# A change to a kernel

A Trainium2 kernel in raw Bass. Each change is traced through the code before it is run; then its result is given, and at the end why.

## The inputs

From the reference program:

~~~python
D_MODEL = 2048
BATCH = 1
SEQ = 256
DEPTH = 2
GRID_W = 64
CTX_LEN = 256
D_MIX = D_MODEL
D_CONV = D_MIX // 4
D_LRU = D_MIX // 4
HEAD_DIM = 128
N_Q_HEADS = (D_MIX // 2) // HEAD_DIM
N_KV_HEADS = 2
GQA_GROUP = N_Q_HEADS // N_KV_HEADS
D_ATTN = N_Q_HEADS * HEAD_DIM
D_KV = N_KV_HEADS * HEAD_DIM
CONV_WIDTH = 31
LRU_CONV_WIDTH = 4
LRU_BLOCKS = 8
LRU_BLOCK = D_LRU // LRU_BLOCKS
LRU_C = 8.0
WINDOW = 128
Q_BLOCK = 128
ROPE_BASE = 10000.0
EPS = 1e-6
OFF_LRU_X = 0
OFF_K = OFF_LRU_X + D_LRU
OFF_V = OFF_K + D_KV
OFF_MEM_END = OFF_V + D_KV
OFF_CONV_GLU = OFF_MEM_END
OFF_CONV_GATE = OFF_CONV_GLU + 2 * D_CONV
OFF_LRU_GATE = OFF_CONV_GATE + D_CONV
OFF_Q = OFF_LRU_GATE + D_LRU
OFF_ATTN_GATE = OFF_Q + D_ATTN
D_IN = OFF_ATTN_GATE + D_ATTN
kernel_name = "hybrid_conv_rglru_swa_prefix_dit"
_drawn_inputs = setup_inputs
def setup_inputs(seed: int = 0) -> dict:
    key = jax.random.key(seed)
    ks = jax.random.split(key, 24)
    f32 = jnp.float32
    def nrm(k, shape, s):
        return jax.random.normal(k, shape, f32) * s
    a0 = jax.random.uniform(ks[20], (DEPTH, 2, D_LRU), f32, 0.9, 0.999)
    return {
        "x": nrm(ks[0], (BATCH, SEQ, D_MODEL), 1.0),
        "c": nrm(ks[1], (BATCH, D_MODEL), 1.0),
        "ctx": nrm(ks[2], (BATCH, CTX_LEN, D_MODEL), 1.0),
        "c_ctx": nrm(ks[3], (D_MODEL,), 1.0),
        "norm_g": 1.0 + nrm(ks[4], (DEPTH, D_MODEL), 0.02),
        "w_ada": nrm(ks[5], (DEPTH, D_MODEL, 3 * D_MODEL), 0.5 * D_MODEL ** -0.5),
        "b_ada": nrm(ks[6], (DEPTH, 3 * D_MODEL), 0.02),
        "w_in": nrm(ks[7], (DEPTH, D_MODEL, D_IN), D_MODEL ** -0.5),
        "dw_w": nrm(ks[8], (DEPTH, CONV_WIDTH, D_CONV), CONV_WIDTH ** -0.5),
        "dw_b": nrm(ks[9], (DEPTH, D_CONV), 0.02),
        "ln_g": 1.0 + nrm(ks[10], (DEPTH, D_CONV), 0.02),
        "ln_b": nrm(ks[11], (DEPTH, D_CONV), 0.02),
        "pw_w": nrm(ks[12], (DEPTH, D_CONV, D_CONV), D_CONV ** -0.5),
        "pw_b": nrm(ks[13], (DEPTH, D_CONV), 0.02),
        "lru_conv_w": nrm(ks[14], (DEPTH, 2, LRU_CONV_WIDTH, D_LRU), LRU_CONV_WIDTH ** -0.5),
        "lru_conv_b": nrm(ks[15], (DEPTH, 2, D_LRU), 0.02),
        "lru_w_r": nrm(ks[16], (DEPTH, 2, LRU_BLOCKS, LRU_BLOCK, LRU_BLOCK), LRU_BLOCK ** -0.5),
        "lru_b_r": nrm(ks[17], (DEPTH, 2, D_LRU), 0.02),
        "lru_w_i": nrm(ks[18], (DEPTH, 2, LRU_BLOCKS, LRU_BLOCK, LRU_BLOCK), LRU_BLOCK ** -0.5),
        "lru_b_i": nrm(ks[19], (DEPTH, 2, D_LRU), 0.02),
        "lru_lam": jnp.log(a0) - jnp.log1p(-a0),
        "attn_sink": nrm(ks[21], (DEPTH, N_Q_HEADS), 1.0),
        "w_out": nrm(ks[22], (DEPTH, D_MIX, D_MODEL), D_MIX ** -0.5),
        "final_g": 1.0 + nrm(ks[23], (D_MODEL,), 0.02),
    }
def setup_inputs(seed=0):
    import zlib
    import numpy as np
    out = dict(_drawn_inputs(seed))
    spreads = {}
    factors = {'ctx': 2.679,
     'norm_g': 8.0,
     'b_ada': 3.052,
     'dw_b': 8.0,
     'ln_g': 8.0,
     'ln_b': 8.0,
     'pw_b': 8.0,
     'lru_conv_b': 5.924,
     'lru_b_r': 8.0,
     'lru_b_i': 8.0,
     'attn_sink': 8.0,
     'final_g': 2.881}
    for name, (base, spread) in spreads.items():
        noise = np.random.default_rng([zlib.crc32(name.encode()), seed]).standard_normal(out[name].shape)
        drawn = base * np.exp(spread * noise) if base else spread * noise
        out[name] = __import__('jax').numpy.asarray(drawn.astype(out[name].dtype))
    for name, factor in factors.items():
        out[name] = (out[name] * factor).astype(out[name].dtype)
    return out
~~~

## The kernel

This version passes the check below. Parts that the changes do not touch are left out, as marked.

~~~python
from contextlib import ExitStack
import numpy as np
import concourse.bass as bass
from concourse import mybir
F32 = mybir.dt.float32
F32R = mybir.dt.float32r
ACT = mybir.ActivationFunctionType
ALU = mybir.AluOpType
AX = mybir.AxisListType
P = 128
D = 2048
DT = D // P
LAT, CTX = 256, 256
TOK = LAT + CTX
LAYERS = 2
HD = 128
HEADS, KV_HEADS, GROUP = 8, 2, 4
SCALE = HD ** -0.5
QB = 128
# ... lines 20 to 24 left out
ADA_KINDS = 3
SHIFT, SCL, GATE = range(3)
# ... lines 27 to 33 left out
BLOCKS = [[("x", t) for t in range(CT)] + first + REST for first in (KV + GLU, GLU + KV)]
NB = len(BLOCKS[0])
B_OUT = NB - DT
B_Q = BLOCKS[0].index(("q", 0))
# ... lines 38 to 40 left out
SIDE = 4
QT = DT // 4
CK = 2
CHUNKS = DT // CK
FRONT = 4
# ... lines 46 to 52 stand in the diff
LRU_TAPS = [[7, 8, 10, 12], [4, 6, 9, 11]]
LRU_MM = [[8, 10, 12, 14], [6, 9, 11, 13]]
LRU_ROOT = [[9, 11, 13, 15], [7, 10, 12, 14]]
LRU_SCAN = [[10, 12, 14, 16], [8, 11, 13, 15]]
CONV_AT = [12, 8]
CONV_TAPS = [[4, 3, 2, 3, 3, 4, 3, 3, 3, 3, 4, 3, 3, 3, 3, 3, 3, 3, 3, 3],
             [1, 1, 2, 0, 6, 7, 6, 5, 1, 2, 3, 2, 1, 3, 2, 4, 4, 1, 2, 3, 3, 3]]
LN_SUM, LN_VAR, LN_ACT = [32, 31], [33, 33], [34, 34]
PW_AT = 35
LAST_GROUPS = [22, 25, 29, 32]
GATE1_AT = 39
SCALE_ON_DVE = {36: [4], 37: [5], 42: [6], 43: [7], 44: [8], 45: [9], 46: [10], 47: [11], 48: [12],
                49: [13], 50: [14], 51: [15]}
SCALE_RING = 39
SCALE_SUM = NB - 4
TP_LAG = [1, 2]
KV_SPLIT = 18
SPLIT = (0,)
ROW_GATES = (0,)
ROPE_AT = [{9: 4, 10: 5, 17: 16, 18: 17, 19: 18, 20: 19, 25: 24, 26: 25, 27: 26, 28: 27},
           {13: 12, 14: 13, 17: 16, 18: 17, 19: 18, 20: 19, 25: 24, 26: 25, 27: 26, 28: 27}]
def groups(l):
    if l == 0:
        out, s = {}, 22
        for kv in range(KV_HEADS):
            for ctx in (False, True):
                for qb in range(2):
                    out[s] = (kv, qb, ctx)
                    s += 2
        return out
    return {s: (kv, qb, False) for s, (kv, qb) in zip(LAST_GROUPS, ((0, 0), (0, 1), (1, 0), (1, 1)))}
# ... lines 84 to 128 left out
def stream():
    plan, gates = ada_plan(), gate1_plan()
    s = []
    for g in range(GROUPS):
        first, chunks = ada0(g), [("chunk", c) for c in group_chunks(g)]
# ... lines 134 to 153 left out
class Counts:
# ... lines 155 to 162 left out
    def up(self, name, *key, by=1):
        s = self.sem(name)
        self.n[name] += by
        self.marks[(name, *key)] = self.n[name]
        return s, by
    def at(self, name, *key):
        return self.sem(name), self.known[(name, *key)] if self.known else 1
    def ago(self, name, n=0):
        return self.sem(name), self.n[name] - n
def program(nc, io, known):
    ctx = ExitStack()
    with ctx:
        def sb(name, shape, dt=F32):
            return ctx.enter_context(nc.sbuf_tensor(name, shape, dt))
        def both(name, shape):
            base = nc.sbuf_base
            return sb(name, shape), nc.alloc_sbuf_tensor_at(name + "_r", shape, F32R, offset=base)
        def pb(name, shape):
            return ctx.enter_context(nc.psum_tensor(name, shape, F32))
        NRAW = 3
        GLU_SLOT, Q_SLOTS, KV_SLOT, BD_SLOT = NRAW, (NRAW + 1, NRAW + 2), NRAW + 3, NRAW + 4
        ADA0_SLOTS, CHUNK_SLOTS = (*range(NRAW), GLU_SLOT, KV_SLOT, BD_SLOT), Q_SLOTS
        parts = sb("h_parts", [P, 2, DT, TOK], F32R)
        hh, hl = parts[:, 0, :, :], parts[:, 1, :, :]
        Y = sb("Y", [P, DT, TOK])
        raw = sb("raw", [P, NRAW, DT * P])
        wh = sb("w_hi", [P, 4, DT // 2 * P], F32R)
        wl = sb("w_lo", [P, 4, DT // 2 * P], F32R)
        T, TR = both("T", [P, 8, TOK])
        glu = sb("glu", [P, CT, 2, PAD + LAT + PAD])
        qreg = sb("qreg", [P, HEADS * TOK])
# ... lines 194 to 196 left out
        tbuf = sb("tbuf", [P, TOK])
        lnr = sb("lnr", [P, TOK])
        cstat = sb("cstat", [P, c_at(DT - 1) + 32])
        adasb = lnr
        small = sb("small", [P, N_SMALL])
        der = sb("der", [P, LAYERS * (2 * 2 * CT + 2 * CT + HEADS)])
        ada = sb("ada", [P, LAYERS, 2, ADA_KINDS * DT])
        A = sb("A", [P, LAYERS, 2, DT])
        st = sb("stats", [P, 6, 4])
# ... lines 206 to 212 left out
        psS = pb("psum_scores", [P, 4, TOK])
# ... lines 214 to 220 left out
        at = {}
# ... lines 222 to 238 left out
        s4n, s4 = cut(LAYERS * 2 * CT), cut(LAYERS * 2 * CT)
        lnhg, lnhb = cut(LAYERS * CT), cut(LAYERS * CT)
        nsink = cut(LAYERS * HEADS)
        C = Counts(nc, ctx, known)
        STREAM = stream()
        where = {s: i for i, s in enumerate(STREAM)}
        PLAN, GATES = ada_plan(), gate1_plan()
        GLOB = LAYERS * NB
        opened = where["w", OPEN[0]]
        beside_ring = [k for b, tiles in SCALE_ON_DVE.items() if b > SCALE_RING for k in tiles]
        SLOT, n, ringed = [], 0, 0
        for i, item in enumerate(STREAM):
            if item[0] == "scale" and item[1] in beside_ring:
                SLOT.append((GLU_SLOT, BD_SLOT)[beside_ring.index(item[1]) % 2])
            elif i >= opened:
                SLOT.append(ringed % NRAW)
                ringed += 1
            elif item[0] == "chunk":
                SLOT.append(CHUNK_SLOTS[item[1] % 2])
            else:
                SLOT.append(ADA0_SLOTS[n % len(ADA0_SLOTS)])
                n += 1
        def arrived(item):
            i = where[item]
            return C.sem(f"raw{SLOT[i]}"), 16 * SLOT[:i + 1].count(SLOT[i])
        def slot(i):
            if SLOT[i] < NRAW:
                return raw[:, SLOT[i], :]
            if SLOT[i] == GLU_SLOT:
                return glu[:, :, :, :].rearrange("p t s w -> p (t s w)")[:, 0:DT * P]
            if SLOT[i] == KV_SLOT:
# ... lines 270 to 306 left out
        def bank(gb):
            l, b = divmod(gb, NB)
            if 6 <= b < OPEN[l]:
                return psM[:, :]
            return psS[:, b - 2, :] if 2 <= b < OPEN[l] else pB[gb % 2][:, :]
        def k_tile(b, i):
            return (i + CT) % DT if b >= B_OUT else i
        def y_parts(l):
            return slice(0, TOK) if l == 0 else slice(LAT, TOK)
        def y_at(l, b):
            if l == 0:
                return [CT - 1] if b == B_OUT else []
            if b == B_OUT:
                return list(range(CT))
            if l and b in (B_OUT - 3, B_OUT - 2):
                half = (DT - CT) // 2
                return list(range(CT + (b - B_OUT + 3) * half, CT + (b - B_OUT + 4) * half))
            return []
        def done_before(l, b):
            last = PLAN.get(b - 1, []) if l == 0 else PLAN[NB] if b == OPEN[l] else []
            return [a[:2] for a in last if a[2] == DT - 1]
        def apart(l, b):
            return l == 1 and B_OUT <= b < NB - 1
        def width(l, b):
            return TOK if l == 0 or BLOCKS[l][b][0] in BOTH else LAT
        def scale_part(i):
            return qreg[:, i * DT * P:(i + 1) * DT * P]
        def Yv(l, m):
            return Y[:, m, :] if l == 0 else Y[:, m, LAT:TOK]
        def segs(ap):
            return ap.rearrange("p (s t) -> p s t", t=LAT)
# ... lines 338 to 341 left out
        def final_parts():
            return [(sum(FINAL[:i]), n) for i, n in enumerate(FINAL)]
# ... lines 344 to 355 left out
        def conv_taps(l, b):
# ... lines 357 to 360 left out
            first = sum(plan[:b - CONV_AT[l]])
# ... lines 362 to 374 left out
        def _(sp):
            sp.dma_start(small[:, 0:N_FIRST], io["small"][:, 0:N_FIRST]).then_inc(*C.up("small_in", by=16))
# ... lines 377 to 379 left out
            sp.dma_start(T[:, 5, 0:3 * P], io["exact"]).then_inc(*C.up("exact_in", by=16))
            def gate_weights(l):
                sp.wait_ge(*(C.at("bd_zero", l) if l not in ROW_GATES else used(last_of(BD_SLOT))))
                for g in range(2):
                    for j in range(2):
                        side, part = (64 * (g ^ j), 0) if l in ROW_GATES else (64 * j, g)
                        sp.dma_start(bd[64 * j:64 * j + 64, part, :, side:side + 64],
                                     io["lru_w"][l, g, j]).then_inc(*C.up("bd_in", l, g, j, by=16))
            def residual(m):
                if m < 2:
                    sp.wait_ge(*C.at("att_out", 0, max(groups(0))))
                else:
                    sp.wait_ge(*C.at("evac_dve", B_OUT + m - 2))
                sp.dma_start(T[:, m % 2, :], io["xT"][:, m, :]).then_inc(*C.up(f"xs{m % 2}", m, by=16))
            def turn(l, s):
# ... lines 395 to 398 left out
                sp.wait_ge(*C.at("evac_act", l * NB + b))
                if n >= 2:
                    sp.wait_ge(*C.at("rope", l, *BLOCKS[l][order[n - 2]]))
                elif l:
                    sp.wait_ge(*C.at("ln_n", 0, CT - 1))
                    sp.wait_ge(*C.at("ada_tp", 1, GATE))
                if l == 0:
                    for step, items in PLAN.items():
                        for rows in items:
                            if step < s and rows[2] == DT - 1:
                                sp.wait_ge(*C.at("ada_tp", *rows[:2]))
# ... lines 410 to 415 left out
            for i, item in enumerate(STREAM):
                freed = None
                if SLOT[i] in SLOT[:i]:
                    freed = i - 1 - SLOT[:i][::-1].index(SLOT[i])
                    sp.wait_ge(*used(freed))
# ... lines 421 to 426 left out
                elif item[0] == "chunk":
                    src = io["w_blocks"][0:OPEN[0], :, item[1] * CK * P:(item[1] + 1) * CK * P].rearrange("b p c -> p b c")
                    dst = dst[:, 0:OPEN[0] * CK * P].rearrange("p (b c) -> p b c", b=OPEN[0])
                elif item[0] == "open":
# ... lines 431 to 433 left out
                elif item[0] == "ada0":
                    kind, c, g = item[1:]
                    k0, n = group_k(c)
                    rows, cols, at0 = D // n, n * P, kind * D + k0 * P
                    src = io["w_ada"][0, g * rows:(g + 1) * rows, at0:at0 + cols].rearrange("(j p) c -> p j c", p=P)
                    dst = dst.rearrange("p (j c) -> p j c", c=cols)
                elif item[0] == "pw":
                    src = io["pw"][item[1]]
                elif item[0] == "gate":
                    src = io["w_ada"][1, item[1] * P:(item[1] + 1) * P, GATE * D:(GATE + 1) * D]
                elif item[0] == "scale":
                    if item[1] == beside_ring[0]:
                        sp.wait_ge(*C.at("evac_dve", BLOCKS[0].index(("cg", CT - 1))))
                    elif item[1] == beside_ring[1]:
                        sp.wait_ge(*C.at("pv", 0, max(groups(0))))
                    src = io["w_ada"][1, item[1] * P:(item[1] + 1) * P, SCL * D:(SCL + 1) * D]
                else:
                    l, kind, k = item[1:]
                    src = io["w_ada"][l, k * P:(k + 1) * P, kind * D:(kind + 1) * D]
                sp.dma_start(dst, src).then_inc(C.sem(f"raw{SLOT[i]}"), 16)
                if item == ("chunk", 1):
                    sp.dma_start(small[:, N_FIRST:N_SMALL], io["small"][:, N_FIRST:N_SMALL]
                                 ).then_inc(*C.up("later_in", by=16))
                if item == ("w", OPEN[0] + 1):
                    gate_weights(0)
                if head and not head[0]:
                    turn(*head)
                if item == ("open", 0):
                    gate_weights(1)
                if item[0] == "w" and 0 <= item[1] - B_OUT - 2 < DT - 2:
# ... lines 464 to 470 stand in the diff
        @block.gpsimd
        def _(pool):
            nc.gpsimd.memset(cstat[:, :], 0.0).then_inc(*C.up("cstat_zero"))
            nc.gpsimd.memset(eps[:, :], EPS).then_inc(*C.up("eps_set"))
            nc.gpsimd.memset(pick[:, :], 0.0).then_inc(*C.up("pick_zero"))
            pool.wait_ge(*C.at("pick_zero"))
            nc.gpsimd.memset(pick[:, 32:33], 1.0).then_inc(*C.up("pick_set"))
            for l in range(LAYERS):
                if l:
                    pool.wait_ge(*C.at("scale_acc", beside_ring[-1 - len(beside_ring) % 2], 1))
                    nc.gpsimd.memset(bd[:, :, :, :], 0.0).then_inc(*C.up("bd_zero", l))
                else:
                    for slot_of_q in Q_SLOTS:
                        pool.wait_ge(*used(last_of(slot_of_q)))
                if l:
                    pool.wait_ge(*C.at("ada_mm", 1, SCL, DT - 1))
                nc.gpsimd.memset(lrux[:, :, :, :], 0.0).then_inc(*C.up("lrux_zero", l))
# ... lines 488 to 493 stand in the diff
            def ada_mm(l, kind, k):
                pe.wait_ge(*arrived(("ada", l, kind, k)))
                w = raw_of(("ada", l, kind, k))
                if k == 0:
                    pe.wait_ge(*(C.at("ada_out", *before(l, kind)) if (l, kind) != (0, GATE) else C.at("ada0_sum", SHIFT, GROUPS - 1)))
                for j in range(4):
                    last = mm(psA[32 * j:32 * j + 32, :], cstat[:, c_at(k):c_at(k) + 32], w[:, j * TOK:(j + 1) * TOK],
                              start=(k == 0), stop=(k == DT - 1), tile_position=(0, 32 * j))
                last.then_inc(*C.up("ada_mm", l, kind, k))
            def scale_sum():
                pe.wait_ge(*C.at("pick_set"))
                pe.wait_ge(*C.at("scale_acc", DT - 1, 1))
                for i in range(2):
                    for j in range(4):
                        last = mm(psA[32 * j:32 * j + 32, :], pick[:, 32 - i:64 - i], scale_part(i)[:, j * TOK:(j + 1) * TOK],
                                  start=False, stop=(i == 1), tile_position=(0, 32 * j))
                last.then_inc(*C.up("ada_mm", 1, SCL, DT - 1))
            def gate_sum():
                pe.wait_ge(*C.at("ada_out", 1, SCL))
                pe.wait_ge(*C.at("gate_acc", DT - 1))
                for j in range(4):
                    last = mm(psA[32 * j:32 * j + 32, :], ones[:, 0:32], kv[:, j * TOK:(j + 1) * TOK],
                              start=True, stop=True, tile_position=(0, 32 * j))
                last.then_inc(*C.up("ada_mm", 1, GATE, DT - 1))
# ... lines 518 to 520 left out
            def ada_tp(l, kind):
                pe.wait_ge(*C.at("ada_rows", l, kind))
                for j in range(4):
                    last = nc.tensor.transpose(psA[:, j * P:(j + 1) * P], adasb[:, j * P:(j + 1) * P], ident)
                last.then_inc(*C.up("ada_tp", l, kind))
            def ada0_mm(kind, c, g):
# ... lines 527 to 531 left out
                for r in range(4):
                    j = 2 * (4 * g + r) if tiles == CK else 4 * g + r
                    o = c_at(j) - (4 if kind == SHIFT else 0)
                    last = mm(psA[32 * r:32 * r + 32, :], cstat[:, o:o + 32], w[:, r * TOK:(r + 1) * TOK],
                              start=(kind == SCL and g == 0), stop=(kind == SHIFT and g == tiles - 1),
                              tile_position=(0, 32 * r))
                last.then_inc(*C.up("ada0_mm", kind, c, g))
            def ada0_tp(c):
                pe.wait_ge(*C.at("ada0_rows", c))
                for j in range(4):
                    last = nc.tensor.transpose(psA[:, j * P:(j + 1) * P], T[:, 6, j * P:(j + 1) * P], ident)
                last.then_inc(*C.up("ada0_tp", c))
            def rms_mm(l):
                n = TOK if l < LAYERS else LAT
                if l == 0:
                    pe.wait_ge(*C.at("rms_add", l, DT - 1))
                    mm(psS[:, 0, 0:n], ones, T[:, 4, 0:n], start=True, stop=True).then_inc(*C.up("rms_mm", l))
# ... lines 549 to 561 left out
            def mm_group(g):
                step = 0
                tp, steps = beside(g)
                for c, front in [(c, front) for c in group_chunks(g) for front in (True, False)]:
                    u = chunk_unit(c, front)
                    pe.wait_ge(*C.at("lo", u))
                    for i in range(CK):
# ... lines 569 to 571 left out
                        for n, b in enumerate(chunk_blocks(front)):
                            if k == 0 and b == 2:
                                pe.wait_ge(*C.at("rms_std", 0))
                            ps = bank(b)
                            at = (n * CK + i) * P
                            hi, lo = wh[:, u % 4, at:at + P], wl[:, u % 4, at:at + P]
                            mm(ps, hi, hh[:, k, :], start=(k == 0), stop=False)
                            mm(ps, hi, hl[:, k, :], start=False, stop=False)
                            last = mm(ps, lo, hh[:, k, :], start=False, stop=(k == DT - 1))
# ... lines 581 to 589 left out
            def quarter_products(quarter, pair, i, t=slice(0, TOK)):
                k = quarter * QT + i
                u = quarter_unit(quarter, pair)
                for c, b in enumerate((2 * pair, 2 * pair + 1)):
                    ps = bank(NB + b)
                    at = (c * QT + i) * P
                    hi, lo = wh[:, u % 4, at:at + P], wl[:, u % 4, at:at + P]
                    mm(ps[:, t], hi, hh[:, k, t], start=(k == 0 and t.start == 0), stop=False)
                    mm(ps[:, t], hi, hl[:, k, t], start=False, stop=False)
                    last = mm(ps[:, t], lo, hh[:, k, t], start=False, stop=(k == DT - 1))
                if i == QT - 1 and t.stop == TOK:
                    last.then_inc(*C.up("mm", u))
            def mm_first_quarter():
                for pair in range(SIDE // 2):
                    pe.wait_ge(*C.at("lo", quarter_unit(0, pair)))
                for b in range(2):
                    pe.wait_ge(*released(NB + b - 2))
                for s in range(2):
                    for i in range(QT):
                        pe.wait_ge(*C.at("h_lo", 1, i, s))
# ... lines 610 to 613 left out
            def mm_quarter(quarter, pair):
                pe.wait_ge(*C.at("lo", quarter_unit(quarter, pair)))
                for i in range(QT):
                    if pair == 0:
                        pe.wait_ge(*C.at("h_lo", 1, quarter * QT + i, 1))
                    quarter_products(quarter, pair, i)
            def mm_half(gb, j, s=None):
                l, b = divmod(gb, NB)
                n = width(l, b)
                ps = bank(gb)
                u = unit(l, b, j)
                pe.wait_ge(*C.at("lo", u))
                if j == 0 and b == PW_AT + 1:
                    pe.wait_ge(*C.at("pw_out", l, CT - 2))
                elif j == 0 and b >= OPEN[l] and s != 1:
                    pe.wait_ge(*released(gb - 2 if b - 2 >= OPEN[l] else l * NB + b % 2))
                slot = u % 4
                t = y_parts(l) if b >= B_OUT else slice(0, n)
                cols = slice(0, n)
                if s is not None:
                    t = cols = tokens(s)
                if s == 1 and j == 0:
                    pe.wait_ge(*C.at("evac_lat", gb))
                for i in range(DT // 2):
                    at = j * DT // 2 + i
                    k = k_tile(b, at)
                    if b == B_OUT:
                        pe.wait_ge(*C.at("y_lo", l, k))
                    hi, lo = wh[:, slot, i * P:(i + 1) * P], wl[:, slot, i * P:(i + 1) * P]
                    if apart(l, b):
                        mm(segs(ps), hi, parts[:, :, k, t], start=(at == 0), stop=(at == DT - 1))
                        last = mm(ps[:, cols], lo, hh[:, k, t], start=False, stop=(at == DT - 1), skip_group_check=True)
                        continue
                    mm(ps[:, cols], hi, hh[:, k, t], start=(at == 0), stop=False)
                    mm(ps[:, cols], hi, hl[:, k, t], start=False, stop=False)
                    last = mm(ps[:, cols], lo, hh[:, k, t], start=False, stop=(at == DT - 1))
                if s != 0:
                    last.then_inc(*C.up("mm", u))
                elif j:
                    last.then_inc(*C.up("mm_lat", gb))
# ... lines 654 to 658 left out
            def lru_mm(l, t):
# ... lines 660 to 666 left out
                for d in range(2):
                    for j in range(2):
                        if l in ROW_GATES:
                            rows = slice(64 * j, 64 * j + 64)
                            last = mm(psS[:, 2 * d + j, :], bd[rows, 0, d * CT + t, :], lru_x(t, d)[rows, :, :],
                                      start=True, stop=True, tile_position=(64 * j, 0))
                        else:
                            last = mm(psS[:, 2 * d + j, :], bd[:, j, d * CT + t, :], lru_x(t, d), start=True, stop=True)
                last.then_inc(*C.up("lru_mm", l, t))
            def scores(l, s):
# ... lines 677 to 688 left out
                if l in SPLIT:
                    k_hi, k_lo = (x[:, kv * TOK:(kv + 1) * TOK] for x in (kv_hi, kv_lo))
                    first = LAT if isctx else 0
                    for g in range(GROUP):
                        q_hi, q_lo = (TR[:, 4 + i, g * QB:(g + 1) * QB] for i in range(2))
                        ps = psS[:, g, first:TOK]
                        mm(ps, q_hi, k_hi[:, first:TOK], start=True, stop=False)
                        mm(ps, q_hi, k_lo[:, first:TOK], start=False, stop=False)
                        last = mm(ps, q_lo, k_hi[:, first:TOK], start=False, stop=isctx)
                        if not isctx:
                            far = (1 - qb) * QB
                            last = mm(psS[:, g, far:far + QB], rounded[:, 0, :], rounded[:, 1 + qb, :],
                                      start=False, stop=True)
                else:
                    t0 = (LAT if isctx else 0) + qb * QB
                    for g in range(GROUP):
                        qt = q[:, GROUP * kv + g, t0:t0 + QB]
                        if isctx:
                            last = mm(psS[:, g, LAT:TOK], qt, kT[:, kv, LAT:TOK], start=True, stop=True)
                        else:
                            mm(psS[:, g, :], qt, kT[:, kv, :], start=True, stop=False)
                            far = (1 - qb) * QB
                            last = mm(psS[:, g, far:far + QB], rounded[:, 0, :], rounded[:, 1 + qb, :],
# ... lines 712 to 714 left out
            def p_tp(l, s):
                isctx = groups(l)[s][2]
                for g in range(GROUP):
                    pe.wait_ge(*C.at("probs", l, s, g))
                    for kt in range(2 if isctx else 0, 4):
                        last = nc.tensor.transpose(psS[:, g, kt * P:(kt + 1) * P], T[:, g, kt * P:(kt + 1) * P], ident)
                    last.then_inc(*C.up("p_tp", l, s, g))
            def pv(l, s):
                kv, qb, isctx = groups(l)[s]
                if l in SPLIT:
                    pe.wait_ge(*C.at("p_lo", l, s, GROUP - 1))
                    pe.wait_ge(*C.at("kv_lo", l, 1))
                    first = 2 if isctx else 0
                    for kt in range(first, 4):
# ... lines 729 to 732 left out
                        last = mm(psS[:, 0, :], v_lo, TR[:, 4 + kt, :], start=False, stop=(kt == 3))
                else:
                    pe.wait_ge(*C.at("pT", l, s, GROUP - 1))
                    pe.wait_ge(*C.at("v_out", l, KV_HEADS - 1))
                    first = 2 if isctx else 0
                    for kt in range(first, 4):
                        last = mm(psS[:, 0, :], v[:, kt, kv * HD:(kv + 1) * HD], T[:, 4 + kt, :],
# ... lines 740 to 747 left out
            def pw_mm(l, m):
# ... lines 749 to 757 left out
                for k in range(CT):
                    if m == 0:
                        pe.wait_ge(*C.at("ln_y", l, k))
                    last = mm(pw_bank(l, m)[:, 0:n], w[:, m, k, :], Yv(l, k), start=(k == 0), stop=(k == CT - 1))
# ... lines 762 to 778 left out
            for gb in range(GLOB):
# ... lines 780 to 809 left out
                if b and BLOCKS[l][b - 1][0] == "v":
# ... lines 811 to 813 left out
                    for kt in range(4):
                        last = nc.tensor.transpose(psM[:, kt * P:(kt + 1) * P], tbuf[:, kt * P:(kt + 1) * P], ident)
# ... lines 816 to 838 left out
        def _(act):
            fn = nc.scalar.activation
            def hi(u):
                item, cols = source(u)
# ... lines 843 to 873 left out
            def scaled(m):
# ... lines 875 to 884 left out
            def rms_std(l):
# ... lines 886 to 913 left out
            def evac(gb):
# ... lines 915 to 919 left out
                ps = bank(gb)[:, 0:n]
# ... lines 921 to 989 left out
                    act.wait_ge(*C.at("pv", l, max(x for x in groups(l) if x < s)))
# ... lines 991 to 1009 left out
                    act.wait_ge(*C.at("pv", l, max(x for x in groups(l) if x < s)))
# ... lines 1011 to 1021 left out
                    act.wait_ge(*C.at("pv", l, max(x for x in groups(l) if x < s)))
# ... lines 1023 to 1050 left out
            for gb in range(GLOB):
# ... lines 1052 to 1119 left out
                if b == LN_SUM[l]:
                    for t in range(CT):
                        act.wait_ge(*C.at("ln_c", l, t))
                        fn(glu_in(l, t), segs(Yv(l, t)), ACT.Square).then_inc(*C.up("ln_sq", l, t))
# ... lines 1124 to 1136 left out
                for m in range(CT if b == PW_AT else 0):
# ... lines 1138 to 1142 left out
                    fn(glu_in(l, m), segs(pw_bank(l, m)[:, 0:n]), ACT.Identity, scale=0.5, bias=at["pw_b"][:, c:c + 1]
                       ).then_inc(*C.up("pw_out", l, m))
                if b - B_OUT >= 1 and gb != NB - 1:
                    square(l + 1, b - B_OUT - 1)
                if gb == NB - 1:
                    norm_in_halves()
                if l and b != B_OUT:
                    y_hi(l, b)
            act.wait_ge(*C.at("derived"))
            fn(tiny[:, 0, 0:1], eps[:, 0:1], ACT.Sqrt).then_inc(*C.up("root_ahead"))
# ... lines 1153 to 1158 stand in the diff
            stt = V.scalar_tensor_tensor
            def y_lo(l, b, tiles=None):
                for k in y_at(l, b) if tiles is None else tiles:
                    dve.wait_ge(*C.at("y_hi", l, k))
                    V.tensor_tensor(hl[:, k, y_parts(l)], Yv(l, k), hh[:, k, y_parts(l)].bitcast(F32), ALU.subtract
                                    ).then_inc(*C.up("y_lo", l, k))
            def lo(u):
                item, cols = source(u)
                n = cols.stop - cols.start
                dve.wait_ge(*C.at("hi", u))
                V.tensor_tensor(wl[:, u % 4, 0:n], raw_of(item)[:, cols], wh[:, u % 4, 0:n].bitcast(F32),
                                ALU.subtract).then_inc(*C.up("lo", u))
            def ada0_out(c):
# ... lines 1172 to 1175 left out
                for kind in (SCL, SHIFT):
                    parts = bass.AP(whole.tensor, whole.offset + (4 if kind == SHIFT else 0),
                                    [whole.ap[0], [1, 2], [P, n], [32, 4]] + halves)
                    V.tensor_reduce(tiny[:, 1 + kind, 0:2 * n].rearrange("p (r q) -> p r q", r=2), parts,
                                    axis=AX.XY if halves else AX.X, op=ALU.add).then_inc(*C.up("ada0_sum", kind, c))
                dve.wait_ge(*C.ago("ada0_sum"))
                for kind in (SCL, SHIFT):
                    at = kind * DT + k
                    for i in range(2):
                        V.tensor_tensor(ada[:, 0, i, at:at + n], tiny[:, 1 + kind, n * i:n * i + n], b_ada[:, 0, at:at + n],
                                        ALU.add).then_inc(*C.up("ada_out", 0, kind, c))
                dve.wait_ge(*C.ago("ada_out"))
                for i in range(2):
                    stt(A[:, 0, i, k:k + n], ada[:, 0, i, SCL * DT + k:SCL * DT + k + n], 1.0,
                        norm_g[:, 0, k:k + n], ALU.add, ALU.mult).then_inc(*C.up("A", 0, i))
                dve.wait_ge(*C.ago("A"))
            def gate_acc(k):
                w, acc = raw_of(("gate", k)), kv[:, :]
                dve.wait_ge(*arrived(("gate", k)))
                if k == 0:
                    V.tensor_scalar(acc, w, cstat[:, c_at(k):c_at(k) + 1], None, ALU.mult).then_inc(*C.up("gate_acc", k))
                else:
                    dve.wait_ge(*C.ago("gate_acc"))
                    stt(acc, w, cstat[:, c_at(k):c_at(k) + 1], acc, ALU.mult, ALU.add).then_inc(*C.up("gate_acc", k))
            def scale_acc(k):
                w = raw_of(("scale", k))
                dve.wait_ge(*arrived(("scale", k)))
                for i in range(2):
                    c = cstat[:, c_at(k) + i:c_at(k) + i + 1]
                    if k == min(min(tiles) for tiles in SCALE_ON_DVE.values()):
                        V.tensor_scalar(scale_part(i), w, c, None, ALU.mult).then_inc(*C.up("scale_acc", k, i))
                    else:
                        dve.wait_ge(*C.ago("scale_acc", 1))
                        stt(scale_part(i), w, c, scale_part(i), ALU.mult, ALU.add).then_inc(*C.up("scale_acc", k, i))
# ... lines 1210 to 1219 left out
            def ada_out(l, kind):
                dve.wait_ge(*C.at("ada_tp", l, kind))
                cols = psA[:, :].rearrange("p (q j r) -> p q j r", q=4, j=4)
# ... lines 1223 to 1243 left out
            def h_lo(l, k):
# ... lines 1245 to 1281 left out
            def rstd(l):
                n = TOK if l < LAYERS else LAT
                dve.wait_ge(*C.at("rms_std", l))
                V.reciprocal(tbuf[:, 0:n], tbuf[:, 0:n]).then_inc(*C.up("rstd", l))
                dve.wait_ge(*C.ago("rstd"))
            def h_chunk(c):
                k = c * CK
                if k:
                    dve.wait_ge(*C.at("h_lo", 0, k - 1, 1))
# ... lines 1291 to 1295 left out
            def h_quarter(quarter):
                for k in range(quarter * QT, (quarter + 1) * QT):
                    dve.wait_ge(*C.at("h_lo", 1, k - 2, 1))
# ... lines 1299 to 1309 left out
            def evac(gb):
# ... lines 1311 to 1313 left out
                ps = bank(gb)[:, 0:n]
                if kind == "a":
# ... lines 1316 to 1318 left out
                    stt(glu_in(l, i), segs(tbuf[:, 0:n]), 1.0, segs(ps), ALU.add, ALU.mult).then_inc(*C.up("evac_dve", gb))
                elif kind == "ag":
                    dve.wait_ge(*C.at("gate_tanh", gb))
                    stt(Yv(l, 8 + i), Yv(l, 8 + i), 1.0, ps, ALU.add, ALU.mult).then_inc(*C.up("evac_dve", gb))
                elif kind in ("lg", "cg"):
                    dve.wait_ge(*C.at("gate_tanh", gb))
                    stt(tbuf[:, 0:n], tbuf[:, 0:n], 1.0, ps, ALU.add, ALU.mult).then_inc(*C.up("gated", gb))
                    dve.wait_ge(*C.ago("gated"))
                    if kind == "lg":
                        stt(Yv(l, 4 + i), tbuf[:, 0:n], 0.5, Yv(l, 4 + i), ALU.mult, ALU.mult
                            ).then_inc(*C.up("evac_dve", gb))
                    else:
                        dve.wait_ge(*C.at("pw_out", l, i))
                        if i == 0:
                            dve.wait_ge(*C.at("pw_mm", l, CT - 1))
                        stt(segs(Yv(l, i)), segs(tbuf[:, 0:n]), 0.5, glu_in(l, i), ALU.mult, ALU.mult
                            ).then_inc(*C.up("evac_dve", gb))
                elif kind == "out":
                    dve.wait_ge(*C.at("mm", unit(0, gb, 1)))
                    if l == 0:
                        dve.wait_ge(*C.at(f"xs{i % 2}", i))
                    if apart(l, b):
                        stt(Y[:, i, 0:LAT], bank(gb)[:, LAT:TOK], ada[:, l, 0, GATE * DT + i:GATE * DT + i + 1],
                            Y[:, i, 0:LAT], ALU.mult, ALU.add).then_inc(*C.up("low_part", gb))
                        dve.wait_ge(*C.ago("low_part"))
                    for s in range(n // LAT):
                        w = slice(s * LAT, (s + 1) * LAT)
                        old = T[:, i % 2, w] if l == 0 else Y[:, i, w]
                        stt(Y[:, i, w], ps[:, w], ada[:, l, s, GATE * DT + i:GATE * DT + i + 1], old, ALU.mult, ALU.add
                            ).then_inc(*C.up("evac_dve", gb))
            def rope(l, b):
                kind, i = BLOCKS[l][b]
                x = rope_of(l, b)
                turned = turned_of(l, b)
                n = list(ROPE_AT[l].values()).index(b)
                dve.wait_ge(*C.at(f"turned{n % 2}", l, kind, i, P - 32))
                V.tensor_tensor(turned, turned, sin, ALU.mult).then_inc(*C.up("rope_t", l, kind, i))
                V.tensor_tensor(x, x, cos, ALU.mult).then_inc(*C.up("rope_c", l, kind, i))
                dve.wait_ge(*C.ago("rope_t"))
                dve.wait_ge(*C.ago("rope_c"))
                V.tensor_tensor(x, x, turned, ALU.add).then_inc(*C.up("rope", l, kind, i))
            def taps(l, t):
                if t == 0:
                    dve.wait_ge(*C.ago("h_lo"))
# ... lines 1363 to 1365 left out
                for k in range(LTAPS):
                    for d in range(2):
# ... lines 1368 to 1374 left out
                        else:
                            dve.wait_ge(*C.ago("taps", 1))
                            stt(out, x, lcw[:, c, k:k + 1], out, ALU.mult, ALU.add).then_inc(*C.up("taps", l, t, d))
            def lru_v(l, t):
                for d in range(2):
                    dve.wait_ge(*C.at("lru_a2", l, t, d))
                    stt(q[:, d, :], q[:, d, :], 1.0, T[:, 4 * d + 1, :], ALU.add, ALU.mult).then_inc(*C.up("lru_v", l, t, d))
# ... lines 1382 to 1385 left out
            def lru_scan(l, t):
                for d in range(2):
                    dve.wait_ge(*C.at("lru_sq", l, t, d))
                    dve.wait_ge(*C.ago("lru_g"))
                    V.tensor_tensor(T[:, 4 * d + 2, :], T[:, 4 * d + 2, :], q[:, d, :], ALU.mult
                                    ).then_inc(*C.up("lru_b", l, t, d))
                dve.wait_ge(*C.ago("lru_b", 1))
# ... lines 1393 to 1395 left out
                dve.wait_ge(*C.ago("lru_b"))
                V.tensor_tensor_scan(r[:, ::-1], T[:, 7, ::-1], T[:, 6, ::-1], 0.0, ALU.mult, ALU.add
                                     ).then_inc(*C.up("lru_scan", l, t))
                dve.wait_ge(*C.ago("lru_scan", 1))
# ... lines 1400 to 1492 left out
            for gb in range(GLOB):
# ... lines 1494 to 1568 left out
                if b == LN_SUM[l]:
                    n = width(l, b)
                    dve.wait_ge(*C.at("ln_sum", l))
                    for t in range(CT):
                        stt(Yv(l, t), psM[:, 0:n], -1.0 / (CT * P), Yv(l, t), ALU.mult, ALU.add).then_inc(*C.up("ln_c", l, t))
                    ln_add(l, "ln_var")
                if b == LN_VAR[l]:
                    n = width(l, b)
                    dve.wait_ge(*C.at("ln_std", l))
                    V.reciprocal(lnr[:, 0:n], lnr[:, 0:n]).then_inc(*C.up("ln_rstd", l))
                    dve.wait_ge(*C.ago("ln_rstd"))
                    for t in range(CT):
                        V.tensor_tensor(Yv(l, t), Yv(l, t), lnr[:, 0:n], ALU.mult).then_inc(*C.up("ln_n", l, t))
                if b == LN_ACT[l]:
                    for t in range(CT):
                        dve.wait_ge(*C.at("ln_z", l, t))
                        stt(segs(Yv(l, t)), glu_in(l, t), 1.0, segs(Yv(l, t)), ALU.add, ALU.mult).then_inc(*C.up("ln_y", l, t))
                if l and b != B_OUT:
                    y_lo(l, b)
                if b > B_OUT and gb != GLOB - 1:
                    rms_add(l + 1, b - B_OUT - 1)
# ... lines 1590 to 1602 stand in the diff
    perm = np.zeros((P, P), np.float32)
    for m in range(P):
        perm[m + 32 if m % 64 < 32 else m - 32, m] = -1.0 if m % 64 < 32 else 1.0
    half = HD // 2
    inv = np.float32(10000.0) ** (-np.arange(0, half, 2, dtype=np.float32) / np.float32(half))
# ... lines 1608 to 1614 left out
def _lay_out(x, c, ctx, c_ctx, norm_g, w_ada, b_ada, w_in, dw_w, dw_b, ln_g, ln_b, pw_w, pw_b, lru_conv_w,
             lru_conv_b, lru_w_r, lru_b_r, lru_w_i, lru_b_i, lru_lam, attn_sink, w_out, final_g):
    def cols(a):
# ... lines 1618 to 1659 left out
~~~

## The check

Each version is built for the chip and then run in the instruction-level simulator with its race detector on. The run must end, and the outputs must be finite and agree with the reference within bounds. A version can fail by a data race, a semaphore race, a deadlock, NaN or inf, wrong values, a read of memory that it has not written, or a refusal by the build. The simulator fills memory that was never written with NaN and refuses most reads of bytes that still belong to an earlier tile. The race detector takes semaphore waits and drains, with what follows from them, as order. Queue order serves between TensorE's matmuls and transposes, except in the row-tile case below; on another engine it does not order a compute instruction's write after an earlier compute instruction's read, whatever the distance. It also counts as data races, when nothing orders them, two engines on one PSUM bank and 32-partition quadrant, reads included; two matmuls from different row tiles of one tiling mode into one bank and quadrant; and two Pool instructions in which different Q7 cores both read or both write the same 16 partitions, the cores being counted from each operand's start partition. A wait on an engine's compute instruction covers its earlier compute instructions. Most reads of SBUF or PSUM bytes last written under another tensor's name are refused, padding included.

## Change 1, to the kernel above

~~~diff
--- before.py
+++ after.py
@@ -46,7 +46,8 @@
 SPAN = (1, 1, 1, 1, 1, 1, 1, 1)
 GROUPS = len(SPAN)
 XPART = 2
-FINAL = (2, 4, 4, 4, 2)
+FINAL = (2, 4, 5, 3, 2)
+ON_POOL = 3
 HALF = DT // 2 * P
 BRIDGE = [14, 4, 6, 8]
 SPLIT_FROM = NB - 2
@@ -464,7 +465,7 @@
                     residual(item[1] - B_OUT - 2)
                 elif item[0] == "open" and item[1] < 2:
                     residual(DT - 2 + item[1])
-            for m, n in final_parts():
+            for m, n in sorted(final_parts(), key=lambda part: part[0] in (11,)):
                 sp.wait_ge(*C.at("final", m))
                 sp.dma_start(io["out"][:, m:m + n, :], Y[:, m:m + n, 0:LAT]).then_inc(*C.up("stored", by=16))
             sp.wait_ge(*C.ago("stored"))
@@ -488,6 +489,13 @@
                 if l == 0:
                     pool.wait_ge(*used(last_of(GLU_SLOT)))
                 nc.gpsimd.memset(glu[:, :, :, :], 0.0).then_inc(*C.up("glu_zero", l))
+            pool.wait_ge(*C.at("rstd_copy"))
+            for m, n in final_parts()[ON_POOL:]:
+                for k in range(m, m + n):
+                    pool.wait_ge(*C.at("scaled", k))
+                nc.gpsimd.tensor_tensor(Y[:, m:m + n, 0:LAT], Y[:, m:m + n, LAT:TOK],
+                                        tbuf[:, LAT:TOK].unsqueeze(1).to_broadcast([P, n, LAT]), ALU.mult
+                                        ).then_inc(*C.up("final", m))
         @block.tensor
         def _(pe):
             mm = nc.tensor.matmul
@@ -1153,6 +1161,8 @@
             square(LAYERS, DT - 1)
             rms_std(LAYERS)
             scaled(DT - 1)
+            act.wait_ge(*C.at("rstd", LAYERS))
+            fn(tbuf[:, LAT:TOK], psS[:, 1, 0:LAT], ACT.Copy).then_inc(*C.up("rstd_copy"))
         @block.vector
         def _(dve):
             V = nc.vector
@@ -1590,13 +1600,15 @@
                 if l == 0:
                     for k in SCALE_ON_DVE.get(b, []):
                         scale_acc(k)
-            rstd(LAYERS)
+            dve.wait_ge(*C.at("rms_std", LAYERS))
+            V.reciprocal(psS[:, 1, 0:LAT], tbuf[:, 0:LAT]).then_inc(*C.up("rstd", LAYERS))
+            dve.wait_ge(*C.ago("rstd"))
             dve.wait_ge(*C.ago("evac_dve"))
-            for m, n in final_parts():
+            for m, n in final_parts()[:ON_POOL]:
                 for k in range(m, m + n):
                     dve.wait_ge(*C.at("scaled", k))
                 V.tensor_tensor(Y[:, m:m + n, 0:LAT], Y[:, m:m + n, LAT:TOK],
-                                tbuf[:, 0:LAT].unsqueeze(1).to_broadcast([P, n, LAT]), ALU.mult).then_inc(*C.up("final", m))
+                                psS[:, 1, 0:LAT].unsqueeze(1).to_broadcast([P, n, LAT]), ALU.mult).then_inc(*C.up("final", m))
         return dict(C.marks)
 def _tables():
     ident = np.eye(P, dtype=np.float32)
~~~

### Trace

1. The hunks in order.
 - `FINAL = (2, 4, 5, 3, 2)` and `ON_POOL = 3`: new part sizes and the split between engines.
 - Sync loop: `sorted(..., key=lambda part: part[0] in (11,))` reorders the waits on `final` and the stores from Y.
 - Pool: a wait on `rstd_copy`, waits on `scaled`, `tensor_tensor` on Y and `tbuf[:, LAT:TOK]`, and an increment of `final`.
 - Scalar: a wait on `rstd`, then `ACT.Copy` from `psS[:, 1, 0:LAT]` to `tbuf[:, LAT:TOK]`, increment of `rstd_copy`.
 - Vector: `rstd(LAYERS)` is replaced by a reciprocal from `tbuf[:, 0:LAT]` into `psS[:, 1, 0:LAT]`; the final loop covers three parts and reads that PSUM region.

2. Do the parts still cover Y? `final_parts()` gives (0,2), (2,4), (6,5), (11,3), (14,2). The sum is 16 = DT. Vector takes tiles 0 to 10, Pool takes 11 to 15. The sorted order on sync is 0, 2, 6, 14, 11; the key is true only for 11 and the sort is stable. Each part is stored once.

3. Are the removed waits kept? `rstd(LAYERS)` waited on `rms_std`, wrote `tbuf[:, 0:n]`, incremented `rstd`, and waited on it. The replacement has `dve.wait_ge(*C.at("rms_std", LAYERS))`, the same increment with key LAYERS, and `C.ago("rstd")`. Nothing is lost.

4. Operand legality. `psS` is `[P, 4, TOK]` in F32, so each index 0 to 3 is 2 KiB, one bank. The reciprocal writes 4-byte elements to PSUM, which the Trainium skill's PSUM page allows for VectorE. The final multiply has one input in SBUF (Y) and one in PSUM, within the limit of one PSUM tensor input. ScalarE may read PSUM. Pool touches only Y and `tbuf`, both in SBUF. The broadcast `[P, n, LAT]` with n = 3 and n = 2 fits the Y slices.

5. Who writes the new reads? `psS[:, 1, 0:LAT]` is written by the reciprocal under the name psS. The copy waits on `C.at("rstd", LAYERS)` before it reads it. `tbuf[:, LAT:TOK]` is written by the copy and Pool waits on `rstd_copy` first. Y's upper half is written by `scaled(k)`, and Pool waits on each of 11, 12, 13 and then 14, 15. No unwritten read shows.

6. Can Pool's write to `Y[:, m:m+n, 0:LAT]` meet an earlier reader? The tile is evacuated by Vector, squared and scaled by Scalar. The copy is Scalar's last instruction, after `square(LAYERS, DT - 1)` and `scaled(DT - 1)`, and a wait on an engine's compute instruction covers its earlier compute instructions. `rstd_copy` therefore covers those Scalar reads, and through `rstd` it covers Vector's evacuations. Within Pool the two multiplies touch different tiles, and every operand starts at partition 0, so the same core serves the same partitions. This place closes on `pool.wait_ge(*C.at("rstd_copy"))`.

7. Can the copy's write of `tbuf[:, LAT:TOK]` meet a Vector reader? The last Vector users of tbuf come before the reciprocal, which the `rstd` wait covers. The new Vector multiply no longer reads tbuf at all. Clean. Earlier users of bank 1 of psS are mostly in omitted lines; the reciprocal follows `rms_std`, itself behind the last matmuls by lines not shown, so nothing is claimed there.

8. Who is on bank 1 of psS after the reciprocal? Scalar: `act.wait_ge(*C.at("rstd", LAYERS))`, then `fn(tbuf[:, LAT:TOK], psS[:, 1, 0:LAT], ACT.Copy)`, a read. Vector, part 0: waits `C.ago("rstd")`, `C.ago("evac_dve")`, `scaled` 0 and 1, then `V.tensor_tensor(... psS[:, 1, 0:LAT].unsqueeze(1)...)`, also a read. Is there an order between these two?
 - Copy before multiply would need Vector to wait on `rstd_copy`. Only Pool waits on it.
 - Multiply before copy would need Scalar to wait on `final`. Only sync waits on it.
 - `scaled(0)`, `scaled(1)` and even `scaled(10)` are increments that Scalar issues before the copy, the last being `scaled(DT - 1)`. They say nothing of the copy.

9. Middle and last trips: part (2,4) waits on scaled 2 to 5, part (6,5) on scaled 6 to 10. None passes the copy either, so all three Vector multiplies are unordered with it. Both engines cover all 128 partitions, so all four quadrants of bank 1 are shared. The PSUM page says ScalarE-read with VectorE-read on one bank and quadrant raises `PSUM_COLLISION`, with colliding reads returning wrong data. The check counts reads as well. This is a data race, and both sides are released by the same `rstd` increment, so it does not depend on a rare schedule.

10. The count on `final`. `C.up` keeps one number per name, `self.n[name] += by`, and the Pool block is traced before Vector's. Marks: part 11 → 1, part 14 → 2, part 0 → 3, part 2 → 4, part 6 → 5. Sync waits for 3, 4, 5, 2, 1. Is any store early? Reaching 3 with at most two Pool increments needs at least one of Vector's, so part 0 is done. Reaching 4 needs two, reaching 5 needs all. The stored values are therefore sound.

11. Step 10 settles only the values. The increments come from two engines with no order among them. The wait for 3 may be met by Vector's three alone, or by Pool's two and Vector's one. That is a wait that different increments can meet, a second fault of the semaphore kind. `sem` itself is in omitted lines, but `up` takes it by name alone. It is met later: Pool's first increment needs the copy and then a three-tile multiply, whereas the bank conflict arises when the copy and part 0 begin.

12. Does anything hang? Pool waits on `rstd_copy` from Scalar, Scalar on `rstd` from Vector, Vector on `rms_std` and `scaled`, which Scalar issues before its new wait. There is no cycle.

13. Weighing: the unordered reads of psS bank 1 by Scalar's copy and Vector's final multiplies are certain on every schedule and come first. The shared `final` semaphore comes after them. The forecast is a data race by PSUM bank conflict.

Verdict before the run: it fails with a data race (chance of passing: 4 in 100).

### Result

The version failed with a data race.

~~~text
PsumBankConflict: PSUM bank conflict (core 0): DVE READ(psum_scores) and the earlier Activation READ(psum_scores) both use PSUM bank 5, partitions 0-31, and nothing orders them: the earlier instruction is Activation instruction #799 and engine DVE is only synchronized with Activation instructions through #797.
Prior Instruction I-9334 : ACT Activation wait:S[rstd]>=4 out=[dt.float32@tbuf_set+256:[[512, 128], [1, 256]]] in=[dt.float32@psum_scores_set+512:[[2048, 128], [1, 256]], 0, 1, 0] func=ActivationFunctionType.Copy  update:S[rstd_copy]++1
Current Instruction I-11937 : DVE TensorTensor wait:S[scaled]>=2 out=[dt.float32@Y_set:[[8192, 128], [512, 2], [1, 256]]] in=[dt.float32@Y_set+256:[[8192, 128], [512, 2], [1, 256]], dt.float32@psum_scores_set+512:[[2048, 128], [0, 2], [1, 256]]] op=AluOpType.mult  update:S[final]++1
~~~

## Trying a fix

Steps 8 and 9 found this: Activation #799 is the copy on `rstd_copy`; the DVE TensorTensor on `scaled>=2` is part 0, synchronized only through #797. Vector needs a wait on `rstd_copy`. Step 11's mixed `final` count needs a separate Pool semaphore.

~~~diff
--- before.py
+++ after.py
@@ -467,5 +467,5 @@
                     residual(DT - 2 + item[1])
             for m, n in sorted(final_parts(), key=lambda part: part[0] in (11,)):
-                sp.wait_ge(*C.at("final", m))
+                sp.wait_ge(*C.at("final_pool" if m >= final_parts()[ON_POOL][0] else "final", m))
                 sp.dma_start(io["out"][:, m:m + n, :], Y[:, m:m + n, 0:LAT]).then_inc(*C.up("stored", by=16))
             sp.wait_ge(*C.ago("stored"))
@@ -496,5 +496,5 @@
                 nc.gpsimd.tensor_tensor(Y[:, m:m + n, 0:LAT], Y[:, m:m + n, LAT:TOK],
                                         tbuf[:, LAT:TOK].unsqueeze(1).to_broadcast([P, n, LAT]), ALU.mult
-                                        ).then_inc(*C.up("final", m))
+                                        ).then_inc(*C.up("final_pool", m))
         @block.tensor
         def _(pe):
@@ -1604,4 +1604,5 @@
             V.reciprocal(psS[:, 1, 0:LAT], tbuf[:, 0:LAT]).then_inc(*C.up("rstd", LAYERS))
             dve.wait_ge(*C.ago("rstd"))
+            dve.wait_ge(*C.at("rstd_copy"))
             dve.wait_ge(*C.ago("evac_dve"))
             for m, n in final_parts()[:ON_POOL]:
~~~

Every Vector multiply now follows the copy, so the two engines never read bank 5 unordered. `final` counts 1 to 3 on Vector alone and `final_pool` 1 to 2 on Pool alone, so each uncounted increment follows the counted ones. The copy needs only `rstd`, issued before the new wait, so no cycle shows. The added semaphore and the Pool multiplies, which the failed run may not have reached, are the remaining risks; passing is likely. Chance of passing: 90 in 100.

The patched version passed the check.

The patched version passed the check; it was not run on a chip. The patch cures the fault: the copy and Vector's multiplies are ordered, and `final` and `final_pool` each have one incrementing engine. No run tested the semaphore hunks alone. "The copy needs only `rstd`" is too narrow: Scalar issues it after `scaled(DT - 1)`. Vector's first multiply therefore now also follows `scaled(DT - 1)` and can overlap neither it nor the copy. The message shows that Vector was already synchronized through #797, two instructions before the copy, so the earlier `scaled` instructions were ordered before that multiply without the patch.

## Why change 1 failed

The deciding rule is in the check's text and the PSUM page: two engines may not use one bank and 32-partition quadrant together, reads included. Before the change the reciprocal stayed in `tbuf`, in SBUF, where Vector alone read it for the final multiplies, and Vector alone incremented `final`.

The second fault, found by reading, has its own rule. Where every increment adds 1, as on `final`, an increment that a `wait_ge` did not count is safe only when it is ordered after the wait or after the increments that the wait counted. Vector's later increments of `final` were ordered after neither where a wait counted Pool's.

A chip would be harmed whenever the reads overlap: the page measured `PSUM_COLLISION` and wrong data for a ScalarE read against a VectorE read. This kernel on a chip: not run.

The trace in hindsight. The forecast was right. Step 8 decided it, by asking which wait orders the copy against the multiply and finding `rstd_copy` awaited by Pool alone. Step 9 extended it to the three Vector parts.

The recount of step 10 holds: `final` marks are 1 and 2 for Pool, 3, 4 and 5 for Vector.

The second fault, in step 11, rests on the left-out `sem`. No message reports it, and no run had it without the first. The patched version does not have it: Pool increments `final_pool`, and sync waits on that name for Pool's parts.

Step 5 on who writes Y's upper half, and step 7 on earlier users of the bank, rested on left-out lines. The check raised nothing there in the patched version.

To carry over. When a shared result moves from SBUF to PSUM, list every engine that reads or writes the bank afterwards and find an order, by a wait or a chain of waits, between each two accesses by different engines that share a quadrant, two reads included. One producer increment that releases both readers does not order them.
